# A change to a kernel

A Trainium2 kernel in raw Bass. Each change is traced through the code before it is run; then its result is given, and at the end why.

## The inputs

From the reference program:

~~~python
D_MODEL = 1024
BATCH = 1
SEQ = 256
DEPTH = 2
N_MIXERS = 3
HEAD_DIM = 64
DIFF_HEADS = D_MODEL // (2 * HEAD_DIM)
ATTN_QBLOCK = 128
DIL_HEADS = D_MODEL // HEAD_DIM
DIL_PATTERNS = ((128, 1), (512, 4), (2048, 16))
DIL_QBLOCK = 64
RWKV_HEADS = D_MODEL // HEAD_DIM
DECAY_LORA = 64
AAA_LORA = 64
GATE_LORA = 128
MEM_LEN = 256
XATT_HEADS = 4
D_FF = 2816
CONV_WIDTH = 3
ALPHA = (2 * DEPTH) ** 0.25
BETA = (8 * DEPTH) ** -0.25
LN_EPS = 1e-5
GN_EPS = 64e-5
NEG_INF = -1e30
N_A = len(range(0, DEPTH, N_MIXERS))
N_B = len(range(1, DEPTH, N_MIXERS))
N_C = len(range(2, DEPTH, N_MIXERS))
GRID_W = 64
CTX_LEN = 256
N_MIXERS_2 = 2
EPS = 1e-6
SSD_EXPAND = 2
D_INNER = SSD_EXPAND * D_MODEL
SSD_HEADDIM = 64
SSD_HEADS = D_INNER // SSD_HEADDIM
SSD_GROUPS = 8
SSD_HPG = SSD_HEADS // SSD_GROUPS
SSD_STATE = 128
SSD_CONV_K = 5
SSD_CHUNK = 64
SSD_GN = SSD_GROUPS * SSD_STATE
SSD_CONV_DIM = D_INNER + 2 * SSD_GN
SSD_PROJ_DIM = D_INNER + SSD_CONV_DIM + 2 * SSD_HEADS
def setup_inputs(seed=0):
    out = dict(first_inputs(seed))
    for name, value in second_inputs(seed + 1).items():
        if name != "x":
            out[name + "_2"] = value
    return out
def setup_inputs(seed=0):
    import zlib
    import numpy as np
    out = dict(_drawn_inputs(seed))
    spreads = {}
    factors = {'diff_lambda': 5.956, 'ssd_d_skip_2': 8.0}
    for name, (base, spread) in spreads.items():
        noise = np.random.default_rng([zlib.crc32(name.encode()), seed]).standard_normal(out[name].shape)
        drawn = base * np.exp(spread * noise) if base else spread * noise
        out[name] = jnp.asarray(drawn.astype(out[name].dtype))
    for name, factor in factors.items():
        out[name] = (out[name] * factor).astype(out[name].dtype)
    return out
~~~

## The kernel

This version passes the check below. Parts that the changes do not touch are left out, as marked.

~~~python
import math
from contextlib import ExitStack, contextmanager
import concourse.bass as bass
import numpy as np
from concourse import mybir
F32 = mybir.dt.float32
F32R = mybir.dt.float32r
I32 = mybir.dt.int32
ALU = mybir.AluOpType
ACT = mybir.ActivationFunctionType
AX = mybir.AxisListType
P = 128
D = 1024
T = 256
NT = T // P
KC = D // P
SLAB = 2048
RING = 4
FF = 2816
FC = FF // P
# ... lines 21 to 40 left out
DRAM = [("dq", 4), ("dk", 4), ("dv", 4), ("dwo", 4),
# ... lines 42 to 48 left out
AT = {}
_at = 0
for _name, _n in DRAM:
# ... lines 52 to 71 stand in the diff
for _name, _n in [("ada_b0", 48), ("ada_b1", 48), ("cw0", 3 * FC), ("cw1", 3 * FC), ("cb0", FC),
                  ("cb1", FC), ("nm0", 8), ("nm1", 8), ("nf0", 8), ("nf1", 8), ("scw", 5 * 32),
                  ("scb", 32), ("snw", 16), ("pb1", 16), ("dww", CONF_K * 8), ("dwb", 8),
                  ("clg", 8), ("clb", 8), ("c", 16)]:
    PT[_name] = slice(_at, _at + _n)
    _at += _n
NPT = _at
ROW = {}
_at = 0
for _name, _n in [("lambda", 256), ("subln", 128), ("dt_bias", 64), ("a_log", 64), ("d_skip", 32)]:
# ... lines 82 to 85 left out
MORE_SEMS = ["in_ctx", "in_wdt", "mod_ready", "n_ready", "abs_ready", "e_ready", "dA_ready",
             "cum_ready", "ean_ready", "cact_ready", "conv_done", "xw_ready", "dec_ready",
             "m_ready", "m_used", "v_ready", "row_used", "out_ready", "qscale_ready",
# ... lines 89 to 95 stand in the diff
        self.n, self.local, self.per, self.i = {}, {}, None, None
    def now(self, key):
        base = self.n.get(key, 0)
        if self.per is None:
            return base
        step = self.per.get(key, 0)
        here = base + self.local.get(key, 0)
        return here + self.i * step if step else here
# ... lines 104 to 119 left out
    def took(self, name, k=1):
        return self.up(("took", name), k)
    def own(self, name):
        return self.up(("own", name))
# ... lines 124 to 127 left out
def build(nc, slabs, x_in, xT_in, memT_in, ctx_in, pt_in, row_in, ln_in, wdt_in, out):
    with ExitStack() as ctx:
        def sb(name, shape, dt=F32):
            return ctx.enter_context(nc.sbuf_tensor(name, shape, dt))
        SEMS = ["v_step", "a_step", "g_step", "slab_begun", "in_x", "in_xT", "in_mem", "in_pt",
                "in_row", "in_ln", "iota", "consts", "x_ready", "y_ready", "var_ready",
                "rstd_ready", "lam_ready", "exp_ready", "s_ready", "p_ready", "r_ready", "a_ready",
# ... lines 135 to 140 stand in the diff
                for r in ("act", "dve")}
        bank = [ctx.enter_context(nc.psum_tensor(f"bank{b}", [P, 512], F32)) for b in range(8)]
# ... lines 143 to 149 left out
        xT = xt2[:, :, T:2 * T]
# ... lines 151 to 158 left out
        pt = sb("pt", [P, NPT])
        row = sb("row", [P, NROW])
        small = sb("small", [P, 576])
        mod = sb("mod", [P, 2, 6, 8, 2])
        sc_in = sb("sc_in", [P, KC, 32])
        xlat = sb("xlat", [P, KC, T])
        arena_at = aligned()
        arena = sb("arena", [P, 28672])
        def cut(at, *dims):
            n = int(np.prod(dims))
            assert at + n <= 28672, (at, dims)
            v = arena[:, at:at + n]
            if len(dims) == 2:
                return v.rearrange("p (a b) -> p a b", a=dims[0])
            if len(dims) == 3:
                return v.rearrange("p (a b c) -> p a b c", a=dims[0], b=dims[1])
            return v
# ... lines 176 to 189 left out
        pick = small[:, 264:296]
# ... lines 191 to 218 left out
        gS = cut(18432, 6, 1024)
        gPT = cut(24576, 4, 1024)
# ... lines 221 to 226 stand in the diff
        xn = [cut(at, NT, D) for at in (8192, 12288, 4096, 12288)]
        def part(name, at, *dims):
            return nc.alloc_sbuf_tensor_at(name, [P, *dims], F32R, offset=at)
        w_lo = part("w_lo", ring_at, RING, SLAB)
        w_hi = part("w_hi", arena_at + 4 * 20480, RING, SLAB)
        x_hi = part("x_hi", arena_at + 4 * 18432, KC, T)
        x_lo = part("x_lo", tri_at, KC, T)
        m_hi = part("m_hi", arena_at + 4 * 6144, KC, T)
        m_lo = part("m_lo", arena_at + 4 * 8192, KC, T)
# ... lines 236 to 249 left out
        ctxN = cut(16384, NT, D)
# ... lines 251 to 258 left out
        wdt = dist0.rearrange("p (k c) -> p k c", k=KC)
# ... lines 260 to 298 left out
        def mod_col(layer, part, c, s):
            return mod[:, layer, part, c, s:s + 1]
# ... lines 301 to 310 stand in the diff
                pool.wait_ge(S["hi_ready"], L.took("hi_ready"))
# ... lines 312 to 390 left out
        def more_vector(v, L, step, network, split_x, by_chunks, norm_stats, norm_scale):
            def rms_tile(tt, dst):
                v.wait_ge(S["sq_ready"], L.took("sq_ready", 2))
                v.scalar_tensor_tensor(out=st_var, in0=sq4[:, 2 * tt:2 * tt + 1].to_broadcast([P, 2]),
                                       scalar=EPS, in1=sq4[:, 2 * tt + 1:2 * tt + 2].to_broadcast([P, 2]),
                                       op0=ALU.add, op1=ALU.add).then_inc(S["var_ready"], 1)
# ... lines 397 to 403 left out
            def gains(layer, part, name):
                g = pt[:, PT[name]].unsqueeze(2).to_broadcast([P, KC, 2])
                v.scalar_tensor_tensor(out=modA_v, in0=mod[:, layer, part, :, :], scalar=1.0,
                                       in1=g, op0=ALU.add, op1=ALU.mult).then_inc(S["mod_ready"], 1)
                v.wait_ge(S["mod_ready"], L.own("mod_ready"))
            def residual(n, after, bias=False, by_row=None):
                for b in (0, 1, 2, 3) if n == 0 else (0, 1):
                    v.wait_ge(free["act"][b], marks["gate"][n][b])
# ... lines 412 to 461 left out
            for q in range(4):
                v.wait_ge(free["act"][4 + q], marks["ctxT"][4 + q])
# ... lines 464 to 480 left out
            for q in range(4):
                v.wait_ge(free["act"][4 + q], marks["latT"][4 + q])
# ... lines 483 to 494 left out
            def steps_of_time():
                u, m, z, z2, s, e = tmp
                v.wait_ge(full["dve"][7], L.filled(7))
                v.tensor_tensor(u, bank[7][:, 0:256].rearrange("p (t h) -> p t h", t=4),
                                row[:, ROW["dt_bias"]].unsqueeze(1).to_broadcast([P, 4, 64]),
                                ALU.add).then_inc(free["dve"][7], 1)
# ... lines 501 to 560 left out
            for b in range(4, 8):
                v.wait_ge(free["act"][b], marks["xs"][b])
            def states(g):
                if g >= 4:
                    v.wait_ge(free["act"][4 + g % 4], marks["states"][4 + g % 4] + g // 4)
# ... lines 566 to 615 left out
            def bounded(q):
# ... lines 617 to 619 left out
                v.tensor_tensor(seg[:, b, :].rearrange("p (d a c) -> p d a c", d=2, a=3)[:, :, 0:3:2, :],
                                bank[b][:, :].rearrange("p (d a c) -> p d a c", d=2, a=2),
                                own_sum.to_broadcast([P, 2, NT, P]), ALU.min) \
                    .then_inc(S["min_ready"], 1)
                v.wait_ge(S["min_ready"], L.own("min_ready"))
            def head(q):
# ... lines 626 to 631 left out
                v.wait_ge(free["act"][q % 2], marks["heads_act"][q % 2] + q // 2 + 1)
# ... lines 633 to 635 left out
            def combine(g):
# ... lines 637 to 648 left out
                v.wait_ge(free["act"][zb], marks["heads_act"][zb] + g // 2 + 1)
# ... lines 650 to 746 left out
        def context(a, L, copy_out, hi, at):
# ... lines 748 to 755 left out
            if at == 8:
                a.wait_ge(S["mod_ready"], L.took("mod_ready"))
                for q in range(4):
                    a.wait_ge(full["act"][4 + q], L.filled(4 + q))
                    for c in range(2):
                        k = 2 * q + c
                        ins = a.activation(sideT[:, k, :], bank[4 + q][:, c * T:(c + 1) * T],
                                           ACT.Identity, scale=modA_v[:, k, 0:1],
                                           bias=mod_col(0, 0, k, 0))
# ... lines 765 to 769 left out
        def more_scalar(a, L, copy_out, proj_T, proj_N, x_to_T, network, hi):
# ... lines 771 to 802 left out
            def first_tap(dst, src, j):
                scw, scb = PT["scw"].start + 64 + j, PT["scb"].start + j
                return a.activation(dst, src, ACT.Identity, scale=pt[:, scw:scw + 1],
                                    bias=pt[:, scb:scb + 1])
# ... lines 807 to 941 left out
            a.wait_ge(S["hT_ready"], L.now("hidden"))
# ... lines 943 to 948 left out
            for j in range(KC):
# ... lines 950 to 952 left out
                a.activation(uraw[:, j, 0:T], bank[j % 4][:, 0:T], ACT.Identity,
                             bias=pt[:, pb1 + j:pb1 + j + 1]).then_inc(S["a_step"], 1)
                a.activation(uraw[:, j, T:2 * T], bank[j % 4][:, T:2 * T], ACT.Sigmoid,
                             bias=pt[:, pb1 + 8 + j:pb1 + 9 + j]).then_inc(free["act"][j % 4], 1)
# ... lines 957 to 976 left out
        def more_tensor(pe, L, free_of, frees, fill, slab, begun, col_T, col_T_split, col_N, rows,
# ... lines 978 to 1006 left out
            def network(stage):
# ... lines 1008 to 1010 left out
                with L.rounds(5, {("act", q): 1 for q in range(4)} | {("took", "lo_ready"): 8}):
                    for u in range(4):
                        col_T_split(stage, u, u, waits=pairs if u == 0 else None)
                for u in range(2):
                    col_T_split(stage, 20 + u, u)
            def half(c, dst, hi_, lo_, new, waits=None):
                if new:
                    pe.wait_ge(S["lo_ready"], L.took("lo_ready"))
                wh, wl = half_of(c), half_slab(w_lo, c)
                for k in range(KC):
                    if waits and k % 2 == 0:
                        pe.wait_ge(S[waits], L.took(waits))
                    ins = pe.matmul(dst, wh[:, k, :], hi_(k), start=(k == 0), stop=False)
                    begun(ins, k == 0 and c % 2 == 0 and waits != "c_split" and (c >= 4 or not new))
# ... lines 1025 to 1027 left out
            ctx = (lambda k: s_hi[:, 0, k, :], lambda k: s_lo[:, k, 0:T])
# ... lines 1029 to 1070 left out
            for j in range(24 + 2):
# ... lines 1072 to 1087 left out
                if j == 6:
# ... lines 1089 to 1092 left out
                    for n, (stream, masks) in enumerate([(2, (0, 1)), (0, (3, 2))]):
                        for tt in range(NT):
                            for d, mk in enumerate(masks):
                                at = n * 128 + tt * 64 + 32 * d
# ... lines 1097 to 1149 left out
            def gate_part(g, j):
                zb, ch = (3, 7)[g % 2], j // 2
# ... lines 1152 to 1213 left out
            def swo_tile(j, tt, ks, hs, begins):
                s = (FIRST["swo"] + j) % RING
                wh = w_swo[j % 4][:, :].rearrange("p (k c) -> p k c", k=2)
                wl = w_lo[:, s, :].rearrange("p (k c) -> p k c", k=2)
                t = slice(tt * P, (tt + 1) * P)
                for k in ks:
                    sh, sl = yT_hi[:, 2 * j + k, t], yT_lo[:, 2 * j + k, t]
                    first, end = j == 0 and k == 0, j == 7 and k == 1
# ... lines 1222 to 1261 left out
            for j in range(KC):
                col_T_split("pw1", j, j % 4, waits=None if j else pairs)
# ... lines 1264 to 1296 left out
        marks = {}
        @block.tensor
        def _(pe):
            L = Ledger(pe, S)
            last = {}
            def free_of(b):
                return free[last.get(b, "act")][b]
            def frees(b):
                return L.now((last.get(b, "act"), b))
            filled_dve = {b: 0 for b in range(8)}
            def fill(ins, b, first, then=None):
                ins.then_inc(full[first][b], 1)
                if first == "dve":
                    filled_dve[b] += 1 if L.per is None else 5
                last[b] = then or first
                L.up((last[b], b))
# ... lines 1313 to 1316 left out
            def slab(stage, u, i=0):
# ... lines 1318 to 1326 stand in the diff
                for ch in range(2):
                    for k in range(KC):
                        ins = pe.matmul(bank[b][:, ch * T:(ch + 1) * T],
# ... lines 1330 to 1333 left out
            def col_N(stage, u, b, reader, src, i=0):
                w = slab(stage, u, i).rearrange("p (k c) -> p k c", k=KC)
                pe.wait_ge(free_of(b), frees(b))
                for tt in range(NT):
                    for k in range(KC):
# ... lines 1339 to 1341 left out
                        begun(ins, tt == 0 and k == 0)
                fill(ins, b, reader)
# ... lines 1344 to 1350 stand in the diff
                s = (FIRST[stage] + u) % RING
                wh = w_hi[:, s, :].rearrange("p (k c) -> p k c", k=KC)
                early = stage in ("f0", "f1")
                wl = (w_hi[:, (s - 1) % RING, :] if early else w_lo[:, s, :]) \
                    .rearrange("p (k c) -> p k c", k=KC)
                dst, c = bank[b][:, ch * T:(ch + 1) * T], slice(ch * P, (ch + 1) * P)
                for k in range(KC):
                    if waits and ch == 0 and k in waits:
# ... lines 1359 to 1374 stand in the diff
            def split_pairs():
                return {2 * q: [(S["x_split"], L.took("x_split"))] for q in range(4)}
            def col_N_split(stage, u, b, src=(x_hi, x_lo)):
                s = pair(stage, u)
                wh = w_hi[:, s, :].rearrange("p (k c) -> p k c", k=KC)
                wl = w_lo[:, s, :].rearrange("p (k c) -> p k c", k=KC)
# ... lines 1381 to 1390 left out
            def rows_split(stage, src=(h_hi, h_lo), n_slabs=FC // 2, ready=("hT_ready", 2), hook=None):
                for b_ in (0, 1, 2, 3):
                    pe.wait_ge(free_of(b_), frees(b_))
                def tile(j, tt, ks, hs, begins):
                    s = (FIRST[stage] + j) % RING
                    wh = w_hi[:, s, :].rearrange("p (k c) -> p k c", k=2)
                    wl = w_lo[:, s, :].rearrange("p (k c) -> p k c", k=2)
                    t = slice(tt * P, (tt + 1) * P)
                    for k in ks:
                        sh, sl = src[0][:, 2 * j + k, t], src[1][:, 2 * j + k, t]
                        first, end = j == 0 and k == 0, j == n_slabs - 1 and k == 1
# ... lines 1402 to 1429 left out
            def rows(stage, n, src):
# ... lines 1431 to 1450 left out
                    tile(j, 0, (0, 1), (0, 1), j == n - 2)
# ... lines 1452 to 1459 stand in the diff
                        pe.wait_ge(free_of(b), frees(b))
                        for k in range(4):
                            c = 4 * q + k
                            dst = bank[b][:, k * P:(k + 1) * P]
# ... lines 1464 to 1470 stand in the diff
                    (col_T if kind == "T" else col_N)(stage, u, u, "act", src)
            def project_split(kind, stage, waits=None):
                for u in range(4):
                    if kind == "T":
# ... lines 1475 to 1481 stand in the diff
                    else:
                        col_N_split(stage, u, 6 + u, (m_hi, m_lo))
# ... lines 1484 to 1490 stand in the diff
                project_split("T", f"xq{layer}", turned_x())
# ... lines 1492 to 1521 left out
            def turn_ctx(j):
                if j == 4:
# ... lines 1524 to 1526 left out
                    for q in range(4):
                        for c in range(2):
                            for tt in range(NT):
                                k = 2 * q + c
                                ins = pe.transpose(
                                    bank[4 + q][:, c * T + tt * P:c * T + (tt + 1) * P],
# ... lines 1533 to 1539 stand in the diff
                for k in range(KC):
# ... lines 1541 to 1555 stand in the diff
                if layer == 0:
                    pe.wait_ge(S["sc_ready"], L.took("sc_ready"))
# ... lines 1558 to 1566 left out
                with L.rounds(5, per | {("took", "lo_ready"): 8}) as i:
                    for u in range(4):
                        ada(stage, 2 * u, u, 2 * i)
                        col_T_split(stage, 2 * u + 1, u, waits=turned if u == 0 else None)
# ... lines 1571 to 1578 stand in the diff
                    if layer:
                        turn_ctx(j)
                rows_split(f"fo{layer}", hook=between)
# ... lines 1582 to 1640 left out
                        turn_head(g)
            rows_split("dwo", (x_hi, x_lo), 4, ("o_split", 2),
# ... lines 1643 to 1651 stand in the diff
                project_split("T", f"gk{g}")
                project_split("N", f"gv{g}")
# ... lines 1654 to 1670 left out
            for q in range(pairs + 3):
# ... lines 1672 to 1687 left out
                if q >= 3:
# ... lines 1689 to 1695 left out
                    at = 0
# ... lines 1697 to 1710 left out
                pe.wait_ge(free_of(b_), frees(b_))
            rows("gwo", 4, goT)
# ... lines 1713 to 1719 stand in the diff
                        rows_split, tokens_to_T, project, for_rounds,
                        lambda r: {b: L.now((r, b)) for b in range(8)}, split_pairs)
        @block.gpsimd
        def _(pool):
# ... lines 1724 to 1726 left out
            pool.dma_start(pt[:, :], pt_in).then_inc(S["in_pt"], 16)
            pool.dma_start(row[:, :], row_in.to_broadcast([P, NROW])).then_inc(S["in_row"], 16)
# ... lines 1729 to 1737 left out
            pool.memset(sc_in[:, :, :], 0.0).then_inc(S["g_step"], 1)
# ... lines 1739 to 1776 left out
            def los(stage, first, slabs_per):
                at = lambda n: n * slabs_per + slabs_per - 1
# ... lines 1779 to 1807 left out
            for k in range(5):
# ... lines 1809 to 1825 left out
                if k == 0:
                    lo("xk1", 0)
                    lo("xk1", 1)
                if k == 1:
                    lo("xk1", 2)
                    lo("xk1", 3)
                    marks["lo_f0"] = L.now(("took", "hi_ready"))
                    lo("f0", 1)
                if k == 4:
                    pool.dma_start(ctxN[:, :, :], ctx_in).then_inc(S["in_ctx"], 16)
                    pool.dma_start(wdt[:, :, :], wdt_in).then_inc(S["in_wdt"], 16)
                if k in (1, 4):
                    los(f"f{k // 4}", 1, 2)
                    for j in range(11):
                        if k == 4 and j == 3:
                            rstd(second=True)
                        lo(f"fo{k // 4}", j)
                if k == 2:
# ... lines 1844 to 1846 left out
        def _(sp):
# ... lines 1848 to 1861 stand in the diff
            def step(ins):
                ins.then_inc(S["v_step"], 1)
                v.wait_ge(S["v_step"], L.own("v_step"))
            def norm_stats(tt, rows):
                for h in range(2):
                    part = x[:, tt, h * 512:(h + 1) * 512]
                    v.wait_ge(full["dve"][2 * tt + h], L.filled(2 * tt + h))
                    v.scalar_tensor_tensor(out=part, in0=part, scalar=ALPHA,
                                           in1=bank[2 * tt + h][:, :], op0=ALU.mult,
                                           op1=ALU.add).then_inc(free["dve"][2 * tt + h], 1)
# ... lines 1872 to 1874 left out
                v.tensor_scalar(st_var, st_mv[:, tt, 1:2].to_broadcast([P, 2]), LN_EPS,
                                None, ALU.add).then_inc(S["var_ready"], 1)
# ... lines 1877 to 1885 left out
            def norm_scale(tt):
                v.wait_ge(S["rstd_ready"], L.took("rstd_ready"))
                for h in range(2):
# ... lines 1889 to 1891 left out
                    v.scalar_tensor_tensor(out=x[:, tt, c], in0=x[:, tt, c],
                                           scalar=st_rstd[:, 0:1], in1=lnrow[:, 1, c],
                                           op0=ALU.mult, op1=ALU.add).then_inc(S["x_ready"], 1)
# ... lines 1895 to 1951 left out
            def turn_ada(u):
                b = 5 + u % 2
                v.wait_ge(full["dve"][b], L.filled(b))
                v.transpose(modR[:, u % 2, :], bank[b][:, 0:256]).then_inc(free["dve"][b], 1)
                v.wait_ge(free["dve"][b], L.freed(b))
# ... lines 1957 to 1965 left out
            def split_x(stage, pieces):
                for b, p in pieces:
                    if stage == "dq":
                        v.wait_ge(S["in_xT"], 16)
                    else:
                        v.wait_ge(free["act"][b], marks["x" + stage][b])
# ... lines 1972 to 1975 left out
            def split_turned(by_class=False):
                for tt in range(NT):
                    for q in range(2):
# ... lines 1979 to 1986 left out
                        v.wait_ge(S["x_hi"], L.took("x_hi"))
# ... lines 1988 to 2000 left out
            def network(stage, conv=None):
# ... lines 2002 to 2015 left out
                with L.rounds(5, per) as i:
                    for u in range(4):
                        if conv is not None:
                            turn_ada(u)
                        (gated if conv is None else convolved)(i, u, conv)
                for u in range(2):
# ... lines 2022 to 2031 stand in the diff
            step(v.tensor_scalar(tmpN[:, 0, 0:512], diff_i, -float(T), None, ALU.add))
# ... lines 2033 to 2068 left out
            v.tensor_reduce(lam2[:, 0:2], lp, AX.X, ALU.add).then_inc(S["lam_ready"], 1)
# ... lines 2070 to 2074 left out
            v.tensor_reduce(pick, ident.rearrange("p (q c) -> p c q", q=4), AX.X,
                            ALU.add).then_inc(S["pick_ready"], 1)
# ... lines 2077 to 2081 left out
            for h in range(DIFF_HEADS + 6):
# ... lines 2083 to 2121 left out
                if 0 <= h - 4 < DIFF_HEADS:
                    g = h - 4
                    v.wait_ge(free["act"][2], marks["pv"] + g + 1)
# ... lines 2125 to 2130 left out
                    v.tensor_scalar(ss16[:, 2 * g:2 * g + 2], ss16[:, 2 * g:2 * g + 2], LN_EPS, None,
                                    ALU.add).then_inc(S["var_o"], 1)
# ... lines 2133 to 2158 left out
            norm_rows(1)
            network("f0", conv=0)
# ... lines 2161 to 2166 stand in the diff
                        slope = 2.0 ** (-8.0 * (2 * q + hh + 1) / DIL_HEADS)
                        i = 4 * (q % 2) + 2 * hh
# ... lines 2169 to 2194 left out
            norm_rows(3)
            split_turned()
# ... lines 2197 to 2202 stand in the diff
        @block.scalar
        def _(a):
            L = Ledger(a, S)
            def copy_out(b, dst, src=None, **kw):
                a.wait_ge(full["act"][b], L.filled(b))
                a.activation(dst, bank[b][:, :] if src is None else src,
                             ACT.Copy if not kw else ACT.Identity, **kw).then_inc(free["act"][b], 1)
                L.freed(b)
# ... lines 2211 to 2214 left out
            def proj_T(dst, stage):
                for u in range(4):
                    ahead_of(stage, u)
                    copy_out(u, dst[:, 2 * u:2 * u + 2, :])
            def proj_N(dst, stage):
                for u in range(4):
# ... lines 2221 to 2230 stand in the diff
                                x_hi[:, ck, :].rearrange("p k (r j) -> p k r j", j=16)
                                [:, :, :, tt * 8:(tt + 1) * 8],
                                bank[b][:, :].rearrange("p (k r j) -> p k r j", k=4, j=8), ACT.Copy)
                        else:
                            ins = a.activation(x_hi[:, ck, tt * P:(tt + 1) * P],
                                               bank[b][:, :].rearrange("p (k c) -> p k c", k=4),
                                               ACT.Copy)
                        ins.then_inc(S["x_hi"], 1)
# ... lines 2239 to 2250 left out
            def hi(stage, u, i=0):
                g = FIRST[stage] + u
                a.wait_ge(landed[g % RING], 16 * (g // RING + 1) + i * 16)
                for h in range(2):
                    c = slice(h * SLAB // 2, (h + 1) * SLAB // 2)
                    a.activation(w_hi[:, g % RING, c], ring[:, g % RING, c], ACT.Copy) \
                        .then_inc(S["hi_ready"], 1)
            def while_norm(kind, stage, dst, then):
                def out(u, b):
                    if kind == "T":
                        copy_out(b, dst[:, 2 * u:2 * u + 2, :])
                    else:
                        copy_out(b, dst[:, :, 256 * u:256 * (u + 1)],
                                 bank[b][:, :].rearrange("p (t c) -> p t c", t=NT))
                for u in range(2):
                    hi(stage, u + 2)
                    out(u, 6 + u)
                x_to_T()
                for u in range(2, 4):
                    if u - 2 < len(then):
                        hi(*then[u - 2])
                    out(u, u - 2)
            def cross(layer):
                proj_T(qT, f"xq{layer}")
                for h in range(XH):
                    a.wait_ge(S["s_ready"], L.took("s_ready"))
                    for tt in range(NT):
                        i = 2 * h + tt
                        ins = a.activation(xP[:, h, tt * T:(tt + 1) * T],
                                           bank[4 + h][:, tt * T:(tt + 1) * T], ACT.Exp,
                                           bias=nmx[:, i:i + 1], scale=1.0 / 16,
# ... lines 2282 to 2295 left out
            def network(func, conv, layer):
                net, out_ = (f"f{layer}", f"fo{layer}") if conv else (f"h{layer}", f"ho{layer}")
                def ada_out(u, j):
                    b = 5 + u % 2
                    a.wait_ge(free["dve"][b], L.up(("turned", b)))
                    a.activation(modC[:, j, :].rearrange("p (c s) -> p c s", s=2),
                                 modR[:, u % 2, :].rearrange("p (c s) -> p c s", s=32)[:, :, 0:2],
                                 ACT.Copy).then_inc(S["ada_kept"], 1)
                def ahead(n, i=0):
# ... lines 2305 to 2312 stand in the diff
                    ahead(4 * i + u) if isinstance(i, int) else ahead(u, i)
                    a.wait_ge(S["hT_ready"], L.n["hidden"] + (i * 4 + (u + 1 - 4)))
                    copy_out(u, raw[:, u, :])
                    a.wait_ge(free["act"][u], L.now(("freed", u)))
                    a.activation(act[:, u, :], raw[:, u, 0:T], func).then_inc(S["act_ready"], 1)
                def one_conv(i, u):
# ... lines 2319 to 2325 left out
                    a.activation(h_hi[:, j, :], act[:, u, :], ACT.Copy).then_inc(S["hh_ready"], 1)
# ... lines 2327 to 2336 left out
                with L.rounds(5, per) as i:
                    for u in range(4):
# ... lines 2339 to 2348 stand in the diff
                L.up("hidden", FC)
            hi("dq", 0)
# ... lines 2351 to 2408 left out
            hi("xk1", 0)
            hi("xk1", 1)
            while_norm("T", "xk1", xkT[1], [("f0", 1)])
# ... lines 2412 to 2421 stand in the diff
            for q in range(pairs + 3):
                for hh in range(2):
# ... lines 2424 to 2436 left out
                    if 2 <= q < pairs + 2:
                        for c in range(2):
                            copy_out(4 + c, gPT[:, 2 * (q % 2) + hh, c * 512:(c + 1) * 512])
            hi("xv1", 0)
            hi("xv1", 1)
# ... lines 2442 to 2448 stand in the diff
    import concourse.bacc as bacc
    from concourse.bass_utils import run_bass_kernel_spmd
    a = {k: np.asarray(v) for k, v in inputs.items()}
    def cols(w, *starts):
        w = w.reshape(KC, P, w.shape[1] // P, P)
        pick = [c for s in starts for c in s]
# ... lines 2455 to 2462 left out
    def with_ada(w, ada):
        net, ada = gated(w), cols(ada, span(0, 6 * D))
# ... lines 2465 to 2468 left out
    for layer in range(2):
# ... lines 2470 to 2480 left out
    slabs = np.concatenate(pieces)
# ... lines 2482 to 2486 left out
    pt = {"ada_b0": col(a["ada_b_2"][0]), "ada_b1": col(a["ada_b_2"][1]),
# ... lines 2488 to 2518 left out
~~~

## The check

Each version is built for the chip and then run in the instruction-level simulator with its race detector on. The run must end, and the outputs must be finite and agree with the reference within bounds. A version can fail by a data race, a semaphore race, a deadlock, NaN or inf, wrong values, a read of memory that it has not written, or a refusal by the build. The simulator fills memory that was never written with NaN and refuses most reads of bytes that still belong to an earlier tile.

## Change 1, to the kernel above

~~~diff
--- before.py
+++ after.py
@@ -52,20 +52,22 @@
     AT[_name] = _at
     _at += _n
 MOVED = {"xk0": "dwo", "xk1": "f0"}
+ASIDE = {"f0": 2, "f1": 2}
 STAGES = []
 for _name, _n in DRAM:
     if _name in MOVED:
         continue
     STAGES += [(k, 4) for k, before in MOVED.items() if before == _name]
-    STAGES.append((_name, _n))
+    STAGES.append((_name, _n - ASIDE.get(_name, 0)))
 SOURCE = [AT[_name] + u for _name, _n in STAGES for u in range(_n)]
 FIRST = {}
 _at = 0
 for _name, _n in STAGES:
     FIRST[_name] = _at
     _at += _n
-SLABS = _at
-assert SLABS % RING == 0
+STREAM = _at
+SLABS = sum(_n for _name, _n in DRAM)
+assert STREAM % RING == 0
 RUNS = [("dq", "dwo"), ("xq0", "xk1"), ("gq0", "gwo"), ("xq1", "f1")]
 PT = {}
 _at = 0
@@ -89,7 +91,7 @@
              "sq_ready", "wdt_hi", "wdt_ready", "c_split", "pre0_ready", "dt_ready", "yz_ready",
              "y_hi", "o_hi", "var_o", "rstd_o", "x_hi", "res_ready", "ada_kept", "hh_ready",
              "ea_ready", "g_off", "h0_used", "y_split", "yy_ready", "ssq_ready",
-             "min_ready"]
+             "min_ready", "late_turned", "late_kept", "mod_late"]
 class Ledger:
     def __init__(self, eng, sems):
         self.eng, self.sems = eng, sems
@@ -135,6 +137,7 @@
                 "pre_ready", "act_ready", "pick_ready", "hi_ready", "lo_ready", "x_split", "o_split", "u_ready", "diag_ready", "mem_split", "hT_ready", "sc_ready", "stored"] + MORE_SEMS
         S = {name: ctx.enter_context(nc.semaphore(name)) for name in SEMS}
         landed = [ctx.enter_context(nc.semaphore(f"slab_landed{s}")) for s in range(RING)]
+        aside_landed = [ctx.enter_context(nc.semaphore(f"aside_landed{s}")) for s in range(2)]
         full = {r: [ctx.enter_context(nc.semaphore(f"full_{r}{b}")) for b in range(8)]
                 for r in ("act", "dve")}
         free = {r: [ctx.enter_context(nc.semaphore(f"free_{r}{b}")) for b in range(8)]
@@ -221,6 +224,10 @@
         goT = tri[:, :, :, :].rearrange("p a b c -> p (a b c)").rearrange("p (a b) -> p a b", a=8)
         modR = cut(15360, 2, 256)
         modC = cut(15872, 24, 16)
+        aside = [cut(11264, KC, 256), cut(16384, KC, 256)]
+        late_raw = xT[:, 5:7, :]
+        late_turn = [xT[:, 7, :], xT[:, 0, :]]
+        late_cols = xT[:, 2, 0:32].rearrange("p (u a) -> p u a", u=2)
         raw = cut(11264, 4, 512)
         pre = cut(13312, 4, T)
         act = cut(14336, 4, T)
@@ -301,10 +308,19 @@
         modA_v = modA.rearrange("p (c s) -> p c s", s=2)
         def modulation(v, L, layer):
             v.wait_ge(full["dve"][4], L.filled(4))
-            bias = pt[:, PT[f"ada_b{layer}"]].unsqueeze(2).to_broadcast([P, 48, 2])
-            v.tensor_tensor(mod[:, layer, :, :, :].rearrange("p a c s -> p (a c) s"),
-                            bank[4][:, 0:96].rearrange("p (a s) -> p a s", s=2), bias,
-                            ALU.add).then_inc(free["dve"][4], 1)
+            chunks = (44, 48)[layer]
+            rows_of = lambda l: mod[:, l, :, :, :].rearrange("p a c s -> p (a c) s")
+            bias = lambda l: pt[:, PT[f"ada_b{l}"]].unsqueeze(2).to_broadcast([P, 48, 2])
+            ins = v.tensor_tensor(rows_of(layer)[:, 0:chunks, :],
+                                  bank[4][:, 0:2 * chunks].rearrange("p (a s) -> p a s", s=2),
+                                  bias(layer)[:, 0:chunks, :], ALU.add)
+            if layer:
+                ins.then_inc(S["mod_late"], 1)
+                v.wait_ge(S["mod_late"], L.own("mod_late"))
+                ins = v.tensor_tensor(rows_of(0)[:, 44:48, :],
+                                      bank[4][:, 96:104].rearrange("p (a s) -> p a s", s=2),
+                                      bias(0)[:, 44:48, :], ALU.add)
+            ins.then_inc(free["dve"][4], 1)
             v.wait_ge(free["dve"][4], L.freed(4))
         def more_pool(pool, L, rstd, ln_rows, lo, los):
             def lo_half(c):
@@ -1318,9 +1334,9 @@
                 g = FIRST[stage] + u
                 pe.wait_ge(landed[g % RING], 16 * (g // RING + 1) + i * 16)
                 return ring[:, g % RING, :]
-            def begun(ins, first, slabs=1):
-                if first and slabs:
-                    ins.then_inc(S["slab_begun"], slabs)
+            def begun(ins, first):
+                if first:
+                    ins.then_inc(S["slab_begun"], 1)
             def col_T(stage, u, b, reader, src, i=0):
                 w = slab(stage, u, i).rearrange("p (k c) -> p k c", k=KC)
                 pe.wait_ge(free_of(b), frees(b))
@@ -1344,7 +1360,7 @@
             def pair(stage, u):
                 pe.wait_ge(S["lo_ready"], L.took("lo_ready", 2))
                 return (FIRST[stage] + u) % RING
-            def col_T_half(stage, u, ch, b, src=(x_hi, x_lo), used_up=False, waits=None):
+            def col_T_half(stage, u, ch, b, src=(x_hi, x_lo), waits=None):
                 if ch == 0:
                     pair(stage, u)
                     pe.wait_ge(free_of(b), frees(b))
@@ -1359,16 +1375,15 @@
                         for sem, count in waits[k]:
                             pe.wait_ge(sem, count)
                     ins = pe.matmul(dst, wh[:, k, c], src[0][:, k, :], start=(k == 0), stop=False)
-                    begun(ins, ch == 0 and k == 0, 2 if early else 1)
-                    ins = pe.matmul(dst, wl[:, k, c], src[0][:, k, :], start=False, stop=False)
-                    begun(ins, used_up and ch == 1 and k == KC - 1)
+                    begun(ins, ch == 0 and k == 0)
+                    pe.matmul(dst, wl[:, k, c], src[0][:, k, :], start=False, stop=False)
                     ins = pe.matmul(dst, wh[:, k, c], src[1][:, k, :], start=False,
                                     stop=(k == KC - 1))
                 if ch == 1:
                     fill(ins, b, "dve" if early else "act")
-            def col_T_split(stage, u, b, src=(x_hi, x_lo), used_up=False, waits=None):
+            def col_T_split(stage, u, b, src=(x_hi, x_lo), waits=None):
                 for ch in range(2):
-                    col_T_half(stage, u, ch, b, src, used_up, waits)
+                    col_T_half(stage, u, ch, b, src, waits)
             def turned_x():
                 return {0: [(free_of(b), frees(b)) for b in (4, 6)],
                         4: [(free_of(b), frees(b)) for b in (5, 7)]}
@@ -1452,8 +1467,10 @@
                 tile(n - 2, 1, (0, 1), (0, 1), False)
                 for h in range(2):
                     tile(n - 1, 1, (0, 1), (h,), h == 0)
-            def tokens_to_T(used_up=False, by_class=False):
+            def tokens_to_T(by_class=False, between=None):
                 for tt in range(NT):
+                    if tt and between:
+                        between()
                     for q in range(2):
                         b = 4 + 2 * tt + q
                         pe.wait_ge(S["x_ready"], L.took("x_ready"))
@@ -1464,7 +1481,6 @@
                             if by_class:
                                 dst = dst.rearrange("p (a b j) -> p j b a", a=4, b=4)
                             ins = pe.transpose(dst, x[:, tt, c * P:(c + 1) * P], ident[:, :])
-                            begun(ins, used_up and tt == 0 and c == 0)
                         fill(ins, b, "act", "dve")
             def project(kind, stage, src):
                 for u in range(4):
@@ -1475,7 +1491,7 @@
                         col_T_split(stage, u, u, waits=waits if u == 0 else None)
                     else:
                         col_N_split(stage, u, u)
-            def while_norm(kind, stage, used_up=False):
+            def while_norm(kind, stage):
                 for u in range(2):
                     if kind == "T":
                         col_T_split(stage, u, 6 + u, (m_hi, m_lo))
@@ -1484,7 +1500,7 @@
                 tokens_to_T()
                 for u in range(2, 4):
                     if kind == "T":
-                        col_T_split(stage, u, u - 2, (m_hi, m_lo), used_up and u == 3)
+                        col_T_split(stage, u, u - 2, (m_hi, m_lo))
                     else:
                         col_N_split(stage, u, u - 2, (m_hi, m_lo))
             def cross(layer):
@@ -1533,7 +1549,7 @@
                                     ctxN[:, tt, k * P:(k + 1) * P], ident[:, :])
                         fill(ins, 4 + q, "act")
                     marks["ctxT"] = {b: L.now(("act", b)) for b in range(8)}
-            def ada(stage, u, r, i=0, last_one=False):
+            def ada(stage, u, r, i=0):
                 w = slab(stage, u, i).rearrange("p (k c) -> p k c", k=KC)
                 b = 5 + r % 2
                 pe.wait_ge(free_of(b), frees(b))
@@ -1541,15 +1557,33 @@
                     q = 32 * (k % 4)
                     ins = pe.matmul(bank[b][q:q + 32, 0:256], sc_in[:, k, :], w[:, k, :],
                                     start=(k < 4), stop=(k >= 4))
-                    begun(ins, k == 0 and last_one)
+                    begun(ins, k == 0)
                 fill(ins, b, "dve")
+            def late_ada(layer, e):
+                b = 6 + e
+                pe.wait_ge(aside_landed[e], 16 * (layer + 1))
+                pe.wait_ge(free_of(b), frees(b))
+                for k in range(KC):
+                    q = 32 * (k % 4)
+                    ins = pe.matmul(bank[b][q:q + 32, 0:256], sc_in[:, k, :], aside[e][:, k, :],
+                                    start=(k < 4), stop=(k >= 4))
+                fill(ins, b, "act")
+                marks.setdefault("late", {}).setdefault(layer, {})[b] = L.now(("act", b))
             def ada_columns(layer):
                 pe.wait_ge(free_of(4), frees(4))
-                pe.wait_ge(S["ada_kept"], 24 * (layer + 1))
+                pe.wait_ge(S["ada_kept"], 22 * (layer + 1))
+                if layer:
+                    pe.wait_ge(S["late_kept"], 4)
+                n = (22, 24)[layer]
                 kept = modC.rearrange("p u (c q s) -> p q (u c) s", c=2, q=4)
+                late = late_cols.rearrange("p u (c q s) -> p q (u c) s", c=2, q=4)
                 for q in range(4):
-                    ins = pe.matmul(bank[4][32 * q:32 * (q + 1), 0:96].rearrange("p (a s) -> p a s", s=2),
-                                    pick, kept[:, q, :, :], start=True, stop=True)
+                    part = bank[4][32 * q:32 * (q + 1), :].rearrange("p (a s) -> p a s", s=2)
+                    ins = pe.matmul(part[:, 0:2 * n, :], pick, kept[:, q, 0:2 * n, :],
+                                    start=True, stop=True)
+                    if layer:
+                        ins = pe.matmul(part[:, 48:52, :], pick, late[:, q, :, :],
+                                        start=True, stop=True)
                 fill(ins, 4, "dve")
             def network(layer):
                 stage = f"f{layer}"
@@ -1571,8 +1605,6 @@
                 for u in range(2):
                     ada(stage, 2 * u, u, 10)
                     col_T_split(stage, 2 * u + 41, u)
-                ada(stage, 4, 2, 10)
-                ada(stage, 5, 3, 10, last_one=True)
                 def between(j):
                     if j == 2:
                         ada_columns(layer)
@@ -1643,9 +1675,10 @@
                        lambda j: [turn_head(g) for g in (6, 7)] if j == 1 else None)
             while_norm("N", "xv0")
             cross(0)
-            while_norm("T", "xk1", used_up=True)
+            while_norm("T", "xk1")
             network(0)
-            tokens_to_T(by_class=True)
+            late_ada(0, 0)
+            tokens_to_T(by_class=True, between=lambda: late_ada(0, 1))
             turned = turned_x()
             for g in range(GROUPS):
                 project_split("T", f"gq{g}", None if g else {0: turned[0] + turned[4]})
@@ -1713,7 +1746,8 @@
             pe.wait_ge(S["mem_split"], L.took("mem_split"))
             while_norm("N", "xv1")
             cross(1)
-            tokens_to_T(used_up=True)
+            late_ada(1, 0)
+            tokens_to_T(between=lambda: late_ada(1, 1))
             marks["x_ready"] = 10 * NT
             network(1)
             more_tensor(pe, L, free_of, frees, fill, slab, begun, col_T, col_T_split, col_N, rows,
@@ -1848,14 +1882,20 @@
             sp.dma_start(xT, xT_in).then_inc(S["in_xT"], 16)
             halves_read = {}
             for layer in range(2):
-                for n in range(2, FC):
-                    halves_read[FIRST[f"f{layer}"] + 2 * n + 1] = marks[f"lo_f{layer}"] + 2 * (n - 1)
-            for g in range(SLABS):
+                for n in range(FC):
+                    halves_read[FIRST[f"f{layer}"] + 2 * n + 1 + RING] = marks[f"lo_f{layer}"] + 2 * (n + 1)
+            for g in range(STREAM):
                 if g in halves_read:
                     sp.wait_ge(S["lo_ready"], halves_read[g])
                 elif g >= RING:
                     sp.wait_ge(S["slab_begun"], g - 2)
                 sp.dma_start(ring[:, g % RING, :], slabs[SOURCE[g]]).then_inc(landed[g % RING], 16)
+                for layer, at in enumerate((FIRST["f0"] + 24, FIRST["xwo1"] + 2)):
+                    if g == at:
+                        for e in range(2):
+                            sp.dma_start(aside[e].rearrange("p a b -> p (a b)"),
+                                         slabs[AT[f"f{layer}"] + 44 + e]) \
+                                .then_inc(aside_landed[e], 16)
         @block.vector
         def _(v):
             L = Ledger(v, S)
@@ -2022,10 +2062,11 @@
                     if conv is not None:
                         turn_ada(u)
                     (gated if conv is None else convolved)(5, u, conv)
-                if conv is not None:
-                    turn_ada(2)
-                    v.wait_ge(S["ada_kept"], 24 * conv + 22)
-                    turn_ada(3)
+            def turn_late(layer):
+                for e in range(2):
+                    v.wait_ge(free["act"][6 + e], marks["late"][layer][6 + e])
+                    v.transpose(late_turn[e], late_raw[:, e, :]).then_inc(S["late_turned"], 1)
+                    v.wait_ge(S["late_turned"], L.own("late_turned"))
             split_x("dq", by_chunks)
             split_mem()
             v.wait_ge(S["iota"], L.took("iota", 3))
@@ -2161,6 +2202,7 @@
             modulation(v, L, 0)
             norm_rows(2)
             split_turned(by_class=True)
+            turn_late(0)
             for q in range(DIL_HEADS // 2 + 1):
                 if q < DIL_HEADS // 2:
                     for hh in range(2):
@@ -2197,6 +2239,7 @@
             cross()
             split_o()
             norm_rows(4)
+            turn_late(1)
             network("f1", conv=1)
             modulation(v, L, 1)
             more_vector(v, L, step, network, split_x, by_chunks, norm_stats, norm_scale)
@@ -2221,10 +2264,20 @@
                     ahead_of(stage, u)
                     copy_out(u, dst[:, :, 256 * u:256 * (u + 1)],
                              bank[u][:, :].rearrange("p (t c) -> p t c", t=NT))
-            def x_to_T(by_class=False):
+            def late_out(e):
+                copy_out(6 + e, late_raw[:, e, :], bank[6 + e][:, 0:256])
+            def late_columns(dst):
+                for e in range(2):
+                    a.wait_ge(S["late_turned"], L.took("late_turned"))
+                    a.activation(dst[:, e, :].rearrange("p (c s) -> p c s", s=2),
+                                 late_turn[e].rearrange("p (c s) -> p c s", s=32)[:, :, 0:2],
+                                 ACT.Copy).then_inc(S["late_kept"], 1)
+            def x_to_T(by_class=False, late=False):
                 for tt in range(NT):
                     for q in range(2):
                         b, ck = 4 + 2 * tt + q, slice(4 * q, 4 * q + 4)
+                        if late and q == 0:
+                            late_out(tt)
                         a.wait_ge(full["act"][b], L.filled(b))
                         if by_class:
                             ins = a.activation(
@@ -2305,8 +2358,8 @@
                     if conv:
                         if n < FC - 2:
                             hi(net, 2 * (n + 2) + 1, 2 * i)
-                        elif n == FC - 1:
-                            hi(out_, 0)
+                        else:
+                            hi(out_, n + 2 - FC)
                     else:
                         hi(net, n + 2, i) if n < FC - 2 else hi(out_, n + 2 - FC)
                 def one(i, u):
@@ -2339,10 +2392,7 @@
                         (one_conv if conv else one)(i, u)
                 for u in range(2):
                     (one_conv if conv else one)(5, u)
-                if conv:
-                    for u in (2, 3):
-                        ada_out(u, 20 + u)
-                for j in range(1 if conv else 2, 11):
+                for j in range(2, 11):
                     if conv and layer == 1:
                         context(a, L, copy_out, hi, j)
                     hi(out_, j)
@@ -2412,10 +2462,12 @@
             network(ACT.Gelu, True, 0)
             hi("gq0", 0)
             hi("gq0", 1)
-            x_to_T(by_class=True)
+            x_to_T(by_class=True, late=True)
             a.wait_ge(S["qscale_ready"], DIL_HEADS)
             for g in range(GROUPS):
                 proj_scaled(gqT[:, 8 * g:8 * g + 8, :], f"gq{g}")
+                if g == 0:
+                    late_columns(late_cols)
                 proj_T(gkT[:, 8 * g:8 * g + 8, :], f"gk{g}")
                 proj_N(gvN[:, :, D * g:D * (g + 1)], f"gv{g}")
             pairs = DIL_HEADS // 2
@@ -2442,7 +2494,8 @@
             while_norm("N", "xv1", xvN, [("xq1", 0), ("xq1", 1)])
             cross(1)
             hi("f1", 1)
-            x_to_T()
+            x_to_T(late=True)
+            late_columns(modC[:, 22:24, :])
             network(ACT.Gelu, True, 1)
             more_scalar(a, L, copy_out, proj_T, proj_N, x_to_T, network, hi)
 def kernel(**inputs):
~~~

### Trace

1. Hunks in order.
   - Stages: f0 and f1 go from 46 to 44 streamed slabs. `STREAM` is the streamed total and `SLABS` the DRAM total.
   - Semaphores: `late_turned`, `late_kept`, `mod_late` and `aside_landed[0..1]` are new.
   - Buffers: `aside` at arena 11264 and 16384, `late_raw`, `late_turn` and `late_cols` in `xT`.
   - `modulation`: 44 chunks for layer 0, then 48 plus layer 0's last 4.
   - PE: `begun` is always 1, `used_up` is gone, `late_ada` uses banks 6 and 7, `ada_columns` adds columns 96..103, and `tokens_to_T` takes `between`.
   - SP: `halves_read` keys change and aside DMAs are added.
   - DVE: `turn_late`. ACT: `late_out`, `late_columns`, and `hi(out_, ...)` moved.

2. Stream sizes. The two stages lose 4 slabs in total, so `STREAM % RING` keeps its residue and the assert holds. Slabs 44 and 45 of each f stage are fetched by `AT[f"f{layer}"] + 44 + e`, inside the DRAM array. fo0 now starts at F+44, with F = `FIRST["f0"]`.

3. `slab_begun`: does the count still free the ring correctly? Before, ada issued no increment and the column product gave 2. Now each gives 1, in slab order. For g = F+4 the wait is F+2, so slabs F and F+1 have begun; PE completes matmuls in order, so ada 0 in slot F%4 is finished. For F+44 the wait is F+42, so slab F+41 has begun and ada slab F+40 is finished. This closes.

4. `halves_read`. n=0 gives key F+5 with value `lo_f + 2`; n=1 gives F+7 with +4. The old values at those keys were 2(2-1)=2 and 4, unchanged. n=20 and 21 give F+45 and F+47, now fo0 slabs 1 and 3, whose slots held net units 20 and 21 (slabs F+41, F+43). Pool's low half reads them last, after `hi_ready`. The ring is safe.

5. Overwriting of `w_hi`. Take slots relative to F. Unit 20 has its high half in slot 1 and low half in slot 0; unit 21 uses slots 3 and 2. The new `hi(out_, 0)` at n=20 writes slot 0, and `hi(out_, 1)` at n=21 writes slot 1. The old `hi(out_, 0)` at n=21 wrote slot 2, unit 21's low half, which is the same relation as the new n=20 write. The placement of the `ahead` call in `one_conv` is left out. Slots 2 and 3 are written by j=2 and 3 after all units.

6. Could F+3 deadlock now that `used_up` is gone? It waits for F+1, which is ada 0's first matmul. That needs slab F and bank 5. Bank 5 is released by DVE's split of turned x, after ACT's `x_to_T`. ACT's network comes later, so the printed lines show no cycle.

7. Banks of the late product. PE does `late_ada(layer,0)` on bank 6, tokens on banks 4 and 5, `late_ada(layer,1)` on bank 7, then tokens on 6 and 7. ACT drains in the order 6, 4, 5, 7, 6, 7. The two orders match for each bank, and `fill(ins, b, "act")` agrees with `copy_out`. Marks are recorded after the fill, so `turn_late` waits for the right release.

8. Counts. `ada_kept` rises 20+2=22 per layer, and the waits are 22 and 44. `late_kept` rises 2+2, and the wait is 4. ACT's `late_columns(modC[:, 22:24, :])` waits for `late_turned`; DVE raises it before `network("f1")` and needs only ACT's releases of banks 6 and 7. No cycle.

9. Shapes. `late_turn[e]` is 256 wide, giving c=8, s=32, of which 2 are kept: 16 values. `late_cols` is 2×16. Regrouped, `late[:, q]` is 4×2 = 8 columns, bank columns 96..103, read as 96:104. The second `start=True` in the same bank and quadrant clears only has_written bits, not data, by the Trainium skill's PSUM page, so columns 0..95 stay. Layer 0's chunks 44..47 are filled at `modulation(v, L, 1)`; the printed reader, `context`, takes its bias from part 0.

10. `aside[0]` covers 11264..13312, exactly `raw`. The printed user of `raw` is `one`, the gated form; the f stages fill their banks for DVE. The body of `one_conv` is left out. The cross-attention buffers that could meet the layer 1 fetch, and the other users of `xT`, are left out too.

11. `aside[1]` covers 16384 to 16384+8·256 = 18432. `ctxN = cut(16384, NT, D)` covers 16384..18432, the same bytes. Who writes ctxN, and when? Pool does, at k == 4: `pool.dma_start(ctxN[:, :, :], ctx_in)`. PE reads `aside[1]` in `late_ada(1, 1)`, called from `tokens_to_T(between=...)` before `network(1)`.

12. Which norm is k=4? At k=0 and k=1 Pool serves the halves of xk1, split around norm 1, then those of f0. So k=1 is the norm before f0 and k=4 the norm before f1, matching DVE's `norm_rows(4)`. The ctxN fetch comes before `los("f1", 1, 2)`, so it is issued right around this norm.

13. Is there an edge from PE's read to Pool's DMA? Pool's neighbouring work is rstd and low halves. The rstd follows DVE's variance; DVE's statistics and scaling of both tiles wait for the xwo1 rows, not for the new product. Even a Pool wait on every `x_ready` would not cover `late_ada(1, 1)`, since DVE can scale tile 1 while PE is still in tile 0's transposes. `hi("f1", 1)`, the ACT work behind the first low half, is issued before `x_to_T(late=True)`, so it carries no order either. Seventeen lines of the Pool loop are left out, but the diff adds nothing on Pool, and the older code had no late product to wait for.

14. Does `aside_landed[1]` close it? It orders SP's fetch before PE's read only. The fetches come from SP and Pool, and the Trainium skill's DMA page says the ordering a kernel author has between DMAs is the completion semaphore. Pool waits for neither `aside_landed` nor bank 7's release in any printed line. Thus ctx_in can replace the ada weights before or during the read. Layer 0 is free of this, as ctxN is not yet fetched.

15. Weighing. Counts, banks and shapes close. The overlap of `aside[1]` with ctxN in layer 1 has no printed order between PE's read and Pool's write; wrong modulation values would be only its consequence. An unseen Pool wait on later PE or ACT work is the remaining route to a pass. The forecast is a data race on arena 16384..18432.

Verdict before the run: it fails with a data race (chance of passing: 26 in 100).

### Result

The version failed with a data race.

~~~text
RaceCondition: Single-core race (core 0)
WRITE(arena) without proper synchronization with prior op READ(arena) which is PE instruction #5902, but this WRITE is only synchronized with PE instructions through #5885. The current op is SDMA packets on SWDGE queue 0 (qPoolDynamic) engines 0,1,2,3,4,5,6,7,8,9,10,11,12,13,14,15 (#10 on engine 0).
Prior Instruction I-5640 :  PE Matmult wait:S[free_dve7]>=10 out=[dt.float32@bank7_set:[[512, 32], [1, 256]]] in=[dt.float32@arena_set+16384:[[28672, 128], [1, 256]], dt.float32@sc_in_set:[[256, 128], [1, 32]]] start_tensor_calc=True stop_tensor_calc=False tile_size=(128, 32) tile_position=(0, 0) 
Current Instruction I-10750 :  PL DMACopy out=[dt.float32@arena_set+16384:[[28672, 128], [1, 2048]]] in=[dt.float32@ctx_dram_set:[[2048, 128], [1, 2048]]] queue=qPoolDynamic mode=Copy oob_is_err=True cce_op=AluOpType.bypass single_packet=False ant_dge_precooked=False  update:S[in_ctx]+=16
~~~

## Trying a fix

Steps 11 to 14 found it: I-5640 is `late_ada(1, 1)` reading `aside[1]` at arena 16384, and I-10750 is Pool's `ctxN` fetch, ordered only through PE #5885. Pool must wait for ACT's release of bank 7, which follows the last of those matmuls.

~~~diff
--- before.py
+++ after.py
@@ -1867,4 +1867,5 @@
                     lo("f0", 1)
                 if k == 4:
+                    pool.wait_ge(free["act"][7], marks["late"][1][7])
                     pool.dma_start(ctxN[:, :, :], ctx_in).then_inc(S["in_ctx"], 16)
                     pool.dma_start(wdt[:, :, :], wdt_in).then_inc(S["in_wdt"], 16)
~~~

The mark is recorded before Pool is traced, and `late_out(1)` releases bank 7 only after the last late matmul, so the fetch follows the read. The new wait could deadlock only if Pool's tile 0 `rstd` came after it, which the left-out lines likely exclude. Later users of `aside[0]`, `xT` and `late_cols` in layer 1 may still hide a second fault. A pass is more likely than not. Chance of passing: 70 in 100.

The patched version passed the check.

The run confirms that Pool's wait on bank 7's release orders the fetch after the read; the patched version was not run on a chip. It cures the fault. The `wdt` fetch and Pool's later low halves now stand behind the wait as well.

The forecast's "could deadlock only if" is too narrow: any Pool work behind the wait that this release needs would do. It guessed at left-out lines.

## Why change 1 failed

The rule, from the code: a DMA that refills bytes which another compute engine reads must be issued behind a wait that descends from the last such read. Before the change PE read no ada weights from those bytes there, so the same Pool lines were safe.

A chip would be exposed too (not run): engines synchronize only through semaphores, by the Trainium skill's architecture page, and no wait of Pool followed PE's read, so ctx data could replace the weights.

The trace in hindsight. Steps 11 to 14 decided it: equal bytes, the norm at k = 4, and no wait of Pool on the late product.

Step 3 is false in "ada issued no increment". The old `begun(ins, k == 0 and last_one)` gave one for the call with `last_one=True`. The conclusion about the new count stands.

Recounted and right: 22 and 44 for `ada_kept`, keys F+5, F+7, F+45 and F+47, columns 96..103.

Step 13 counts too few omitted lines of the Pool loop. Lines 1809 to 1825 are seventeen, but the body of `if k == 2:` is left out too; it does not run at k = 4.

Step 13 relied on the seventeen lines holding no wait that covers the late product; the failing run settles that. Steps 5 and 10 left `one_conv` and other buffers open; the patched version, with the same lines, settles them for the simulator only.

To carry over. When new data is parked in a region that another queue's DMA later refills, follow that DMA's waits back to the last read of the parked data. A wait on the surrounding norm or on an earlier PE instruction does not cover a product issued after it.
